# A change to a kernel

A Trainium2 kernel in raw Bass. Each change is traced through the code before it is run; then its result is given, and at the end why.

## The inputs

From the reference program:

~~~python
D_MODEL = 1024
BATCH = 1
SEQ = 256
DEPTH = 2
CHUNK = 64
N_MIXERS = 2
EPS = 1e-6
GDN_QK_HEADS = 8
GDN_V_HEADS = 16
GDN_HEAD_DIM = 128
GDN_QK_WIDTH = GDN_QK_HEADS * GDN_HEAD_DIM
GDN_V_WIDTH = GDN_V_HEADS * GDN_HEAD_DIM
GDN_CONV_CH = 2 * GDN_QK_WIDTH + GDN_V_WIDTH
GDN_IN_WIDTH = GDN_CONV_CH + GDN_V_WIDTH + 2 * GDN_V_HEADS
CONV_WIDTH = 4
FOX_HEADS = 16
FOX_HEAD_DIM = 64
FOX_WIDTH = FOX_HEADS * FOX_HEAD_DIM
FOX_IN_WIDTH = 4 * FOX_WIDTH + FOX_HEADS
Q_BLOCK = 128
N_LAYERS_A = (DEPTH + 1) // 2
N_LAYERS_B = DEPTH // 2
DEPTH_2 = 1
N_HEADS = 16
N_KV_HEADS = 2
GROUP = N_HEADS // N_KV_HEADS
HEAD_DIM = 64
WINDOW = 128
BLOCK = 128
ATTN_SCALE = 1.0 / math.sqrt(HEAD_DIM)
NEG_INF = -1e30
POOL_WINDOWS = (2, 4, 8, 16)
N_POOL_GROUPS = len(POOL_WINDOWS)
POOL_GROUP = 128
POOL_W = N_POOL_GROUPS * POOL_GROUP
Q_W = N_HEADS * HEAD_DIM
KV_W = N_KV_HEADS * HEAD_DIM
IN_W = Q_W + 2 * KV_W + POOL_W + 2 * D_MODEL
PEER_HEADS = 8
N_KEYS = 128
D_KEY = 256
def setup_inputs(seed=0):
    out = dict(first_inputs(seed))
    for name, value in second_inputs(seed + 1).items():
        if name != "x":
            out[name + "_2"] = value
    return out
def setup_inputs(seed=0):
    import zlib
    import numpy as np
    out = dict(_drawn_inputs(seed))
    spreads = {}
    factors = {'b_qn_w': 3.872, 'b_kn_w': 3.876, 'b_in_2': 2.671, 'attn_sinks_2': 6.22}
    for name, (base, spread) in spreads.items():
        noise = np.random.default_rng([zlib.crc32(name.encode()), seed]).standard_normal(out[name].shape)
        drawn = base * np.exp(spread * noise) if base else spread * noise
        out[name] = __import__('jax').numpy.asarray(drawn.astype(out[name].dtype))
    for name, factor in factors.items():
        out[name] = (out[name] * factor).astype(out[name].dtype)
    return out
~~~

## The kernel

This version passes the check below. Parts that the changes do not touch are left out, as marked.

~~~python
from contextlib import ExitStack
import concourse.bass as bass
from concourse import mybir
F32 = mybir.dt.float32
R32 = mybir.dt.float32r
B16 = mybir.dt.bfloat16
U32 = mybir.dt.uint32
ALU = mybir.AluOpType
ACT = mybir.ActivationFunctionType
AX_X = mybir.AxisListType.X
P = 128
D = 1024
KC = D // P
S = 256
TT = S // P
TW = 256
NEG = -1.0e30
GQ = 8
GV = 16
GCONV = 4096
FH = 16
FD = 64
IN_BLOCKS = 30
PH = 8
TK = 16
NK = 128
N_ADA = 8
T_AIN = N_ADA
T_AOUT = T_AIN + 24
T_BIN = T_AOUT + 8
T_BOUT = T_BIN + 16
T_CIN = T_BOUT + 4
T_PUP = T_CIN + 15
T_AUP = T_PUP + 4
T_WO = T_AUP + 4
T_WQ = T_WO + 4
T_END = T_WQ + 8
def program(nc, x, c, norm_w, ada_w, ada_b, a_w_in, a_conv_w, a_A_log, a_dt_bias, a_norm_w, a_w_out,
# ... lines 39 to 42 left out
    with ctx:
        def sb(name, shape, dt=F32):
            return ctx.enter_context(nc.sbuf_tensor(name, shape, dt))
        def sem(name):
            return ctx.enter_context(nc.semaphore(name))
        AR = sb("arena", [P, 32768])
        RAW01 = sb("raw01", [P, 2 * KC * TW])
        WHI = sb("w_hi", [P, 2, KC, TW], R32)
        WLO = sb("w_lo", [P, 2, KC, TW], R32)
        XHI = sb("x_hi", [P, KC, S], R32)
        XLO = sb("x_lo", [P, KC, S], R32)
        SMALL = sb("small", [P, 2624])
        CONDR = sb("cond_rows", [P, KC, P])
        def at(off, n, tensor=AR):
            return tensor[:, off:off + n]
        RAW = [at(0, 2048, RAW01), at(2048, 2048, RAW01), at(28672, 2048), at(30720, 2048)]
        RAW = [r.rearrange("p (k n) -> p k n", k=KC) for r in RAW]
        X = at(0, 2048).rearrange("p (a n) -> p a n", a=TT)
        GATE = at(2048, 2048).rearrange("p (l n) -> p l n", l=2)
        BLK = at(4096, 8192).rearrange("p (b t) -> p b t", t=S)
        ZB = at(12288, 4096).rearrange("p (b t) -> p b t", t=S)
        T0 = 16384
        XN = at(T0, 2048).rearrange("p (a n) -> p a n", a=TT)
        H = at(T0 + 2048, 2048).rearrange("p (k t) -> p k t", k=KC)
        JUNK = at(T0 + 4096, 2048).rearrange("p (a n) -> p a n", a=TT)
        pos = [0]
        def small(n, p=P):
            pos[0] += n
            assert pos[0] <= 2624, pos[0]
            return SMALL[0:p, pos[0] - n:pos[0]]
        ident = small(128)
        ones = small(128)
        ident16 = small(64).bitcast(B16)
        mask_s = small(128).bitcast(B16)
        mask_d = mask_s[:, 128:256]
        bd64 = small(128)
        COLS = small(238)
        NSC = small(16).rearrange("p (l k) -> p l k", l=2)
        NSH = small(16).rearrange("p (l k) -> p l k", l=2)
        eps6 = small(1)
        eps5 = small(1)
# ... lines 84 to 87 left out
        MC = small(16)
# ... lines 89 to 92 left out
        sink = small(16)
        heads16 = small(3)
        eA = small(1)
        TAILW = small(256 + 128)
        TWA = TAILW[:, 0:256].rearrange("p (k n) -> p k n", k=KC)
        TWB = TAILW[:, 256:384].rearrange("p (k n) -> p k n", k=KC)
        rowf = small(16, 1)
        iota = small(128)
        pshare = small(768)
        NGT = pshare[:, 0:32].rearrange("p (c h) -> p c h", c=2)
        BT = pshare[:, 32:64].rearrange("p (c h) -> p c h", c=2)
        EGT = pshare[:, 64:80]
        NBE = pshare[:, 80:96]
        NM = pshare[:, 96:100].rearrange("p (g a) -> p g a", g=2)
        SUMS = pshare[:, 100:104].rearrange("p (g a) -> p g a", g=2)
        ESK = pshare[:, 104:108].rearrange("p (g a) -> p g a", g=2)
        RC = pshare[:, 108:112].rearrange("p (g a) -> p g a", g=2)
        HKT = pshare.rearrange("p (a t) -> p a t", a=3)
        ps = [ctx.enter_context(nc.psum_tensor(f"ps{b}", [P, 512], F32)) for b in range(8)]
        x_in, vec_in, rows_in, bias_in = sem("x_in"), sem("vec_in"), sem("rows_in"), sem("bias_in")
        gate_in = sem("gate_in")
        raw_in = [sem(f"raw_in{s}") for s in range(4)]
        raw_free = sem("raw_free")
        hi_ready, lo_ready = sem("hi_ready"), sem("lo_ready")
# ... lines 117 to 135 left out
        def pair(name):
            return [sem(f"{name}0"), sem(f"{name}1")]
# ... lines 138 to 159 left out
            sem("hkt_ready"), sem("ohi_ready"), sem("ohj_abs"), sem("ohj_ready"), sem("g_ps"), sem("g_built"), sem("sk_T"), sem("skt_ready"),
            sem("t1_ready"))
        u_in, v_in = pair("u_in"), pair("v_in")
        (ut_ready, uth_ready, utl_ready, a_ready, gelu_done, high_ready, low_ready, v_done) = (
            sem("ut_ready"), sem("uth_ready"), sem("utl_ready"), sem("a_ready"), sem("gelu_done"),
            sem("high_ready"), sem("low_ready"), sem("v_done"))
        block = ctx.enter_context(nc.Block())
        def raw_slot(base, u):
            return (base + u) % 4
        def raw_count(base, i, u):
            n = base + u
            quads = 48 * ((n - T_WQ) // 4 + 1) if n >= T_WQ else 0
            gates = (0, 0, 32 + 16 * GQ, 32)[n % 4] if n >= T_AOUT else 0
            return 16 * i + (16 * (n // 4 + 1) + gates + quads)
        def w_slot(base, u):
            return (base - N_ADA + u) % 2
        def nth(i, g, n=1, stage=0, stages=1, more=0):
            return 2 * n * stages * i + (2 * n * stage + n * (g + 1) + more)
        def tile_no(base, i, u):
            return 4 * i + (base - N_ADA + u + 1)
        def product_no(base, i, u):
            return tile_no(base, i, u) - (8 if base >= T_BIN else 0)
        def bank(base, u):
            return ps[(base - N_ADA + u) % 2]
        def conv_col(tap, b):
            return COLS[:, tap * 32 + b:tap * 32 + b + 1]
        CW, CN, CB, CP, CMX, CFF, CAN, CQN, CKN, CC = 0, 128, 144, 174, 178, 186, 194, 195, 196, 197
        CADA = 206
        VEC_ROWS = 110
# ... lines 189 to 193 left out
        def bcast(ap, n):
            return ap.unsqueeze(1).broadcast_to([P, n, ap.shape[1]])
        off = [T0]
        def temp(n):
            off[0] += n
            assert off[0] <= T0 + 9984, off[0]
            return at(off[0] - n, n)
        def two(ap):
            return ap.rearrange("p (a b) -> p a b", a=2)
        CR = [two(at(T0 + 5120 + 512 * s_, 512)) for s_ in range(2)]
        CY = [two(at(T0 + 6144 + 512 * s_, 512)) for s_ in range(2)]
        BG = at(T0 + 10752, 512)
        TLY = AR[0:16, T0 + 9984:T0 + 10240]
        TLE = AR[0:16, T0 + 10240:T0 + 10496]
        TLL = AR[0:16, T0 + 10496:T0 + 10752]
        SQ, RN = [temp(512)], [temp(512)]
        QT, KT = temp(256), temp(256)
# ... lines 211 to 220 left out
        LMASK = at(27648, 1024)
# ... lines 222 to 225 left out
        DIAG = two(at(26624, 256))
        GATEW = [at(4096 + 2048 * u, 2048).rearrange("p (k n) -> p k n", k=KC) for u in range(4)]
# ... lines 228 to 235 left out
        NCB = at(aq + 4608, 256)
# ... lines 237 to 239 left out
        RES = at(T0 + 10240, 512)
        FNW = at(2048, 1024)
# ... lines 242 to 245 left out
        SEL = two(at(12288 + 3584, 256))
        MG = at(12288, 2048).rearrange("p (b t) -> p b t", t=S)
        PL = at(T0, 1024).rearrange("p (j t) -> p j t", j=4)
        PLb = at(T0 + 1024, 1024).rearrange("p (j t) -> p j t", j=4)
        INV = at(T0 + 2048, 1024).rearrange("p (j t) -> p j t", j=4)
        PO = at(T0 + 3072, 1024).rearrange("p (j t) -> p j t", j=4)
        WG = at(11776, 512).rearrange("p (j d) -> p j d", j=4)
        SKR = at(4096, 2048).rearrange("p (m d) -> p m d", d=P)
        SKT = at(T0 + 4096, 2048).rearrange("p (m k) -> p m k", k=P)
        QP = two(at(T0 + 6144, 1024))
        SC = at(12288, 4096).rearrange("p (h n) -> p h n", h=PH)
        o_ = T0 + 7168
        SCS, TMP = at(o_, 512), at(o_ + 512, 512)
        TV = at(o_ + 1024, 64).rearrange("p (a k) -> p a k", k=TK)
        TI = at(o_ + 1088, 64).bitcast(U32).rearrange("p (a k) -> p a k", k=TK)
        FV = at(o_ + 1152, 32).rearrange("p (a k) -> p a k", k=TK)
        FI = at(o_ + 1184, 32).bitcast(U32).rearrange("p (a k) -> p a k", k=TK)
        CAND, CTMP = two(at(o_ + 1216, 512)), two(at(o_ + 1728, 512))
        EQ = at(o_ + 2240, 1024).rearrange("p (q m) -> p q m", q=2)
        PLC = at(o_ + 3264, 64).bitcast(U32).rearrange("p (q m) -> p q m", q=2)
        PLF = ps[2][:, 0:64].rearrange("p (q m) -> p q m", q=2)
        TIF = ps[2][:, 64:128].rearrange("p (a k) -> p a k", k=TK)
        TVA = ps[2][:, 128:192].rearrange("p (a k) -> p a k", k=TK)
        ONE = ps[2][:, 192:224].rearrange("p (a k) -> p a k", k=TK)
        FVA = at(28672, 256).rearrange("p (t h k) -> p t h k", t=TT, h=PH)
        IDX = at(28928, 768).rearrange("p (a n) -> p a n", a=3)
        WSUM = at(29696, 16)
        OHJ, OHI = (RAW01[:, o:o + 2048].rearrange("p (u q n) -> p u q n", u=4, q=4) for o in (0, 2048))
        GW = AR[:, :].rearrange("p (e t) -> p e t", t=S)
        URAW = [RAW01[:, 1024 * s_:1024 * s_ + 1024] for s_ in range(2)]
        UT = [RAW01[:, 2048 + 1024 * s_:3072 + 1024 * s_] for s_ in range(2)]
        VRAW = [RAW01[:, o:o + 1024] for o in (2048, 3072, 0, 1024)]
        whf, wlf = WHI[:, :, :, :].rearrange("p s k n -> p (s k n)"), WLO[:, :, :, :].rearrange("p s k n -> p (s k n)")
        UTH, UTL = ([f[:, 1024 * s_:1024 * s_ + 1024] for s_ in range(4)] for f in (whf, wlf))
        VH, VL = UTH, UTL
        GAH, GAL = XHI[:, 0:4, :], XLO[:, 0:4, :]
        def kof(n):
            return 4 if T_PUP <= n < T_AUP else KC
        def sync_end(sp):
            sp.wait_ge(nt_row, 4)
            sp.dma_start(out.rearrange("b (a p) n -> p (b a) n", p=P), X).then_inc(out_done, 16)
            sp.wait_ge(out_done, 16)
        @block.sync
        def _(sp):
            def load(base, i, u, w, col, rows=D):
                if base + u < N_ADA + 4:
                    sp.wait_ge(raw_free, 4 * i + (base + u + 1))
                else:
                    sp.wait_ge(lo_ready, 4 * i + (base + u - N_ADA - 3))
                k = rows // P
                src = w[:, bass.ds(col, TW)].rearrange("(k p) n -> p k n", p=P)
                sp.dma_start(RAW[raw_slot(base, u)][:, 0:k, :], src).then_inc(raw_in[raw_slot(base, u)], 16)
            def ada(u):
                load(0, 0, u, ada_w[0], TW * u)
# ... lines 300 to 334 left out
            for l in range(2):
                sp.dma_start(GATE[:, l, :], ada_b[l:l + 1, 2 * D:3 * D].broadcast_to([P, D])).then_inc(bias_in, 16)
            with sp.Fori(0, 5) as i:
                for u in range(4):
# ... lines 339 to 354 left out
            for u in range(4):
                src = ada_w[1][:, 2 * D + TW * u:2 * D + TW * u + TW]
                sp.dma_start(GATEW[u], src.rearrange("(k p) n -> p k n", p=P)).then_inc(gate_in, 16)
            for kh in range(2):
                for u in range(2 if kh == 0 else 0, 4):
# ... lines 360 to 365 left out
            sp.wait_ge(x_ready, 2)
            sp.dma_start(FNW, first_final_w.unsqueeze(0).broadcast_to([P, D])).then_inc(fn_in, 16)
            with sp.Fori(0, 3) as i:
                for u in range(4):
# ... lines 370 to 380 left out
            def load_quads(u):
                sp.wait_ge(lo_ready, T_WQ + u - N_ADA - 3)
                slot = raw_slot(T_WQ, u)
                for q in range(4):
                    src = w_query[0, 256 * q:256 * q + 256, TW * u:TW * u + TW].rearrange("(k i) n -> i k n", i=32)
                    sp.dma_start(RAW[slot][32 * q:32 * q + 32, :, :], src).then_inc(raw_in[slot], 16)
            for u in range(4):
                load_quads(u)
# ... lines 389 to 393 left out
            def load_experts(u, row):
                for q in range(4):
                    src = u_experts[0, row, 256 * q:256 * q + 256].rearrange("(a j) c -> j a c", j=32)
                    sp.dma_start(URAW[u][32 * q:32 * q + 32, :].rearrange("p (a c) -> p a c", a=4), src).then_inc(u_in[u], 16)
            for u in range(2):
                load_experts(u, slice(128 * u, 128 * u + 128))
            with sp.Fori(0, 63) as i:
                for u in range(2):
                    sp.wait_ge(ut_ready, 2 * i + (u + 1))
                    load_experts(u, bass.ds(256 * i + (128 * u + 256), 128))
            sp.wait_ge(g_ps, 4 + S // 4)
            for u in range(4):
                sp.dma_start(VRAW[u], v_experts[0, 128 * u:128 * u + 128, :]).then_inc((v_in + u_in)[u], 16)
            with sp.Fori(0, 31) as i:
# ... lines 408 to 410 left out
            sp.wait_ge(low_ready, 24)
            sp.dma_start(FNW, ln_final_g.unsqueeze(0).broadcast_to([P, D])).then_inc(fn_in, 16)
            sync_end(sp)
        @block.gpsimd
        def _(pool):
            steps = [0]
            def step(ins):
                steps[0] += 1
                ins.then_inc(pool_step, 1)
                pool.wait_ge(pool_step, steps[0])
            def keep(o, base, pattern, mult, fill=0.0, op=ALU.is_ge):
                step(pool.affine_select(out=o, in_=o, compare_op=op, fill=fill, base=base, pattern=pattern,
                                        channel_multiplier=mult))
# ... lines 424 to 475 left out
            with pool.Fori(0, 32) as i:
                for e in range(4):
                    pool.wait_ge(uth_ready, 4 * i + (e + 1))
                    pool.tensor_tensor(UTL[e], UT[e % 2], UTH[e].bitcast(F32), ALU.subtract).then_inc(utl_ready, 1)
        @block.scalar
        def _(act):
            def exp_and_ln():
                act.preload_act_table_set("natural_log_exp_and_others")
            def hi(base, i, u, k=KC):
                slot = w_slot(base, u)
                act.wait_ge(raw_in[raw_slot(base, u)], raw_count(base, i, u))
                act.wait_ge(tile_done, tile_no(base, i, u))
                act.activation(WHI[:, slot, 0:k, :], RAW[raw_slot(base, u)][:, 0:k, :], ACT.Copy).then_inc(hi_ready, 1)
            def product(base, i, u):
                act.wait_ge(tile_done, tile_no(base, i, u) + 2)
            def split_half(r, half, src, k=KC):
                ks = slice(half * k // 2, (half + 1) * k // 2)
                act.activation(XHI[:, ks, :], src[:, ks, :], ACT.Copy).then_inc(xhi_ready, 1)
            def split_x(r, src, used, k=KC):
                act.wait_ge(tile_done, used + 2)
                for half in range(2):
                    split_half(r, half, src, k)
            def statistics(r, eps):
                act.wait_ge(x_ready, r + 1)
                for t in range(TT):
                    act.activation(JUNK[:, t, :], X[:, t, :], ACT.Square, accum_out=ss[:, t:t + 1]).then_inc(nt_ss, 1)
                act.wait_ge(nt_ss, 2 * r + 2)
                act.activation(lnss, ss, ACT.Ln, scale=1.0 / D, bias=eps).then_inc(nt_ln, 1)
                act.wait_ge(nt_ln, r + 1)
                act.activation(rstd, lnss, ACT.Exp, scale=-0.5).then_inc(nt_rstd, 1)
# ... lines 506 to 541 left out
            def silu(i, n):
                act.wait_ge(cv_acc, 24 * i + (6 * n + 6))
                act.activation(BLK[:, bass.ds(8 * i + 2 * n, 2), :], CY[n % 2], ACT.Silu).then_inc(cv_out, 1)
            def convolve(i, n):
                hi(T_AIN, i, n + 2)
                product(T_AIN, i, n)
                act.activation(CR[n % 2], bank(T_AIN, n)[:, :], ACT.Copy).then_inc(bank_free, 1)
                act.wait_ge(bank_free, 4 * i + (n + 3))
                for b in range(2):
                    act.activation(CY[n % 2][:, b, :], CR[n % 2][:, b, :], ACT.Copy,
                                   scale=COLS[:, bass.ds(8 * i + (2 * n + b + 96), 1)]).then_inc(cv_y, 1)
                if n:
                    silu(i, n - 1)
# ... lines 555 to 569 left out
            def squares_a(j, g):
                act.activation(SQ[g][:, 0:256], BLK[:, bass.ds(j, 1), :], ACT.Square).then_inc(g_sq, 1)
                act.activation(SQ[g][:, 256:512], BLK[:, bass.ds(j + 8, 1), :], ACT.Square).then_inc(g_sq, 1)
            def norms_a(i, more=True):
                for g in range(2):
                    act.wait_ge(g_norm, 4 * i + (2 * g + 2))
                    act.wait_ge(g_sum, 2 * i + (g + 1))
                    act.activation(RN[g], ps[6 + g][:, :], ACT.Ln, bias=eps6).then_inc(g_ln, 1)
                    if more:
                        squares_a(2 * i + (g + 2), g)
                for g in range(2):
                    act.wait_ge(g_ln, 2 * i + (g + 3))
                    act.activation(RN[g], RN[g], ACT.Exp, scale=-0.5).then_inc(g_rn, 1)
# ... lines 583 to 588 left out
            def values(j):
                for g in range(2):
                    act.activation(VS[g], BLK[:, bass.ds(2 * j + (16 + g), 1), :], ACT.Copy).then_inc(h_vs, 1)
# ... lines 592 to 662 left out
            def squares(j, first=False):
                if not first:
                    act.wait_ge(a_vt, j)
                act.activation(aSQ[:, 0:256], BLK[:, bass.ds(j, 1), :], ACT.Square).then_inc(a_sq, 1)
                act.activation(aSQ[:, 256:512], BLK[:, bass.ds(j + 8, 1), :], ACT.Square).then_inc(a_sq, 1)
                act.activation(aVS, BLK[:, bass.ds(j + 16, 1), :], ACT.Copy).then_inc(a_vs, 1)
            def norms(j):
                act.wait_ge(a_ss, j + 1)
                act.activation(aRN, ps[0][:, :], ACT.Ln, scale=1.0 / FD, bias=eps6).then_inc(a_ln, 1)
                act.wait_ge(a_ln, j + 1)
                act.activation(aRN, aRN, ACT.Exp, scale=-0.5).then_inc(a_rn, 1)
            def attention(i, it0, layer_b, more=True):
                if layer_b and more:
                    squares(i + 1)
                for g in range(2):
# ... lines 678 to 682 left out
                    if not layer_b:
                        act.activation(ESK[:, g, :], NM[:, g, :], ACT.Exp,
                                       bias=sink[:, bass.ds(2 * i + (2 * it0 - 16 + g), 1)]).then_inc(a_sk, 1)
                if layer_b and more:
                    norms(i + 1)
                for g in range(2):
                    act.wait_ge(a_tp, nth(i, g, more=2 * it0))
                    act.activation(aPT[g], ps[3 + 2 * g][:, 0:384], ACT.Copy).then_inc(a_pt, 1)
            act.wait_ge(bank_free, 2 + 24 + 16)
            squares(0, True)
# ... lines 693 to 702 left out
            def project(u0, i, u, func):
                hi(T_CIN + u0, i, u + 1, k=kof(T_CIN + u0 + u + 1) if u0 + u + 1 == 15 else KC)
                product(T_CIN + u0, i, u)
                for b in range(2):
                    blk = 8 * i + (2 * (u0 + u) + b)
                    ins = act.activation(BLK[:, bass.ds(blk, 1), :], bank(T_CIN + u0, u)[:, b * S:b * S + S], func,
                                         bias=COLS[:, bass.ds(blk + CB, 1)])
                ins.then_inc(bank_free, 1)
# ... lines 711 to 720 left out
            act.wait_ge(c_kT, 1)
            act.activation(cK, ps[6][:, :], ACT.Copy).then_inc(c_k, 1)
            for it0 in (8, 12):
                with act.Fori(0, 3) as i:
# ... lines 725 to 727 left out
            for j in range(4):
                act.activation(PO[:, j, :], ps[4 + j // 2][:, (j % 2) * S:(j % 2) * S + S], ACT.Copy,
                               scale=COLS[:, CP + j:CP + j + 1]).then_inc(c_pos, 1)
            act.wait_ge(c_pos, 4)
            split_x(6, PO, 67, k=4)
# ... lines 733 to 743 left out
            for a in range(4):
                act.wait_ge(sk_T, a + 1)
                act.activation(SKT[:, 4 * a:4 * a + 4, :], ps[2 + a][:, :], ACT.Copy).then_inc(skt_ready, 1)
            for n in range(PH):
                if n < PH - 1:
                    hi(T_WQ, 0, n + 1)
                product(T_WQ, 0, n)
                act.wait_ge(sc_ready, n + 1)
                act.activation(QP[:, n % 2, :], bank(T_WQ, n)[:, :], ACT.Copy).then_inc(bank_free, 1)
            act.preload_act_table_set("gelu_and_others")
            act.sem_inc(gelu_done, 2)
            def u_high(e0, i, k):
                e = e0 + k
                if e > 3:
                    act.wait_ge(a_ready, 4 * i + (e - 2))
                act.wait_ge(ut_ready, 4 * i + (e + 1))
                act.activation(UTH[e % 4], UT[e % 2], ACT.Copy).then_inc(uth_ready, 1)
            def gelu(e0, i, k):
                e = e0 + k
                act.wait_ge(a_ready, 4 * i + (e + 2))
                act.activation(GW[:, bass.ds(4 * i + e, 1), :], ps[e % 2][:, 0:256], ACT.Gelu).then_inc(gelu_done, 1)
            for e in range(3):
                u_high(e, 0, 0)
            u_high(3, 0, 0)
            gelu(0, 0, 0)
            for k in range(1, 4):
                u_high(3 + k, 0, 0)
                gelu(k, 0, 0)
            with act.Fori(0, 15) as i:
                for k in range(4):
                    u_high(7, i, k)
                    gelu(4, i, k)
            wgt = IDX[:, 2, :]
            act.wait_ge(pick, 1)
            act.activation(wgt, wgt, ACT.Exp).then_inc(w_exp, 1)
            act.preload_act_table_set("gelu_and_others")
            with act.Fori(0, 15) as i:
                for k in range(4):
                    u_high(67, i, k)
                    gelu(64, i, k)
            u_high(127, 0, 0)
            for k in range(4):
                gelu(124 + k, 0, 0)
            act.wait_ge(hkt_ready, 2)
            def distance(c, i):
                g = c % 4
                act.wait_ge(g_ps, 4 * i + (c + 1))
                for q in range(4):
                    ins = act.activation(OHJ[:, g, q, :], iota, ACT.Abs, bias=HKT[:, 1, bass.ds(16 * i + (4 * c + q), 1)])
                ins.then_inc(ohj_abs, 1)
            def rows_j(c, i):
                act.wait_ge(ohj_abs, 4 * i + (c + 1))
                act.activation(OHJ[:, c % 4, :, :], OHJ[:, c % 4, :, :], ACT.Relu, scale=-1.0, bias=ones[:, 0:1]).then_inc(ohj_ready, 1)
            distance(0, 0)
            with act.Fori(0, S // 16 - 1) as i:
                for c in range(4):
                    distance(c + 1, i)
                    rows_j(c, i)
            for c in range(S // 4 - 4, S // 4):
                if c < S // 4 - 1:
                    distance(c + 1, 0)
                rows_j(c, 0)
            act.wait_ge(g_built, 4 + S // 4)
            with act.Fori(0, 32) as i:
                for u in range(4):
                    act.wait_ge((v_in + u_in)[u], 16 * i + (16 if u < 2 else 16 + 64 * 64))
                    act.wait_ge(v_done, 4 * i + (u + 1))
                    act.activation(VH[u], VRAW[u], ACT.Copy).then_inc(high_ready, 1)
                    act.activation(GAH[:, u, :], GW[:, bass.ds(4 * i + u, 1), :], ACT.Copy).then_inc(high_ready, 1)
            exp_and_ln()
            statistics(5, eps5)
        @block.vector
        def _(v):
            def lo(base, i, u, k=KC):
                slot = w_slot(base, u)
                v.wait_ge(hi_ready, tile_no(base, i, u))
                v.tensor_tensor(WLO[:, slot, 0:k, :], RAW[raw_slot(base, u)][:, 0:k, :],
                                WHI[:, slot, 0:k, :].bitcast(F32), ALU.subtract).then_inc(lo_ready, 1)
            def product(base, i, u):
                v.wait_ge(tile_done, tile_no(base, i, u) + 2)
            def split_x(r, src, k=KC):
                for half in range(2):
                    ks = slice(half * k // 2, (half + 1) * k // 2)
                    v.wait_ge(xhi_ready, 2 * r + half + 1)
                    v.tensor_tensor(XLO[:, ks, :], src[:, ks, :], XHI[:, ks, :].bitcast(F32), ALU.subtract).then_inc(x_split, 1)
            def norm(r):
                if r:
                    v.wait_ge(x_ready, r + 1)
                v.wait_ge(nt_rstd, r + 1)
                for t in range(TT):
                    xn, x_ = XN[:, t, :], X[:, t, :]
                    if r == 4:
                        xn = xn.rearrange("p (k q i) -> p q k i", k=KC, q=4)
                        x_ = x_.rearrange("p (q k i) -> p q k i", k=KC, q=4)
                    v.tensor_scalar(xn, x_, rstd[:, t:t + 1], None, ALU.mult).then_inc(nt_xn, 1)
            pieces = [4]
            def residual(base, u, l):
                product(base, 0, u)
                cols = slice((u % 4) * TW, (u % 4) * TW + TW)
                if l is not None:
                    v.wait_ge(res_m, pieces[0])
                    r3 = two(RES)
                    v.tensor_tensor(r3, two(bank(base, u)[:, :]), bcast(GATE[:, l, cols], 2), ALU.mult).then_inc(bank_free, 1)
                    v.wait_ge(bank_free, product_no(base, 0, u) + 2)
                    v.tensor_tensor(X[:, :, cols], X[:, :, cols], r3, ALU.add).then_inc(res_m, 1)
                else:
                    v.tensor_tensor(X[:, :, cols], X[:, :, cols], two(bank(base, u)[:, :]), ALU.add).then_inc(bank_free, 1)
                pieces[0] += 1
            def row_norm(r, w):
                v.wait_ge(nt_rstd, r + 1)
                for t in range(TT):
                    v.scalar_tensor_tensor(X[:, t, :], X[:, t, :], rstd[:, t:t + 1], w, ALU.mult, ALU.mult).then_inc(nt_row, 1)
# ... lines 856 to 859 left out
            v.wait_ge(cond_ready, 1)
            v.tensor_copy(CONDR[:, :, :], condT.unsqueeze(2).broadcast_to([P, KC, P])).then_inc(cond_ready, 1)
            v.wait_ge(x_in, 16)
            v.sem_inc(x_ready, 1)
            norm(0)
            def modulation(l, shift, scale, n):
                bias = COLS[:, CADA + 16 * l:CADA + 16 * l + 16]
                v.tensor_tensor(NSH[:, l, :], shift, bias[:, 0:8], ALU.add).then_inc(mod_cols, 1)
                v.scalar_tensor_tensor(NSC[:, l, :], scale, 1.0, bias[:, 8:16], ALU.add, ALU.add).then_inc(mod_cols, 1)
                v.wait_ge(mod_cols, n + 2)
                v.tensor_tensor(NSC[:, l, :], NSC[:, l, :], COLS[:, CN + 8 * l:CN + 8 * l + 8], ALU.mult).then_inc(mod_cols, 1)
            for n in range(8):
# ... lines 872 to 875 left out
                v.wait_ge(ada_free, n + 3)
                v.tensor_reduce(MC[:, 2 * n:2 * n + 2], DIAG, AX_X, ALU.add).then_inc(mod_diag, 1)
            v.wait_ge(mod_diag, 8)
            v.wait_ge(cols_ready, 1)
# ... lines 880 to 885 left out
            def gates(l, banks):
                for h in range(2):
                    v.tensor_tensor(GATE[:, l, 512 * h:512 * h + 512], GATE[:, l, 512 * h:512 * h + 512], banks[h][:, :],
                                    ALU.add).then_inc(gate_ready, 1)
# ... lines 890 to 935 left out
            def begin(j):
                v.tensor_scalar(QT.unsqueeze(1), BLK[:, bass.ds(j, 1), :], 1.0, None, ALU.mult).then_inc(g_qk, 1)
                v.tensor_scalar(KT.unsqueeze(1), BLK[:, bass.ds(j + 8, 1), :], 1.0, None, ALU.mult).then_inc(g_qk, 1)
                for g in range(2):
                    v.tensor_scalar(GBh[g], BG, ident[:, bass.ds(2 * j + g, 1)], None, ALU.mult).then_inc(h_gb, 1)
# ... lines 941 to 1060 left out
            def values(j):
                v.wait_ge(a_vt, j + 1)
                for g in range(2):
                    v.tensor_copy(aVP[:, :, g, 64 * g:64 * g + 64], two(ps[7][:, 0:256])[:, :, 64 * g:64 * g + 64]).then_inc(a_vp, 1)
# ... lines 1065 to 1178 left out
            def u_turn(step, e0, i, k):
                e = e0 + k
                s_ = e % 2
                v.wait_ge(u_in[s_], 32 * step * i + 64 * (e // 2 + 1))
                v.wait_ge(utl_ready, step * i + (e + 1))
                v.transpose(UT[s_].rearrange("p (k a j) -> p a k j", k=KC, a=4),
                            URAW[s_].rearrange("p (a k i) -> p a k i", a=4, k=KC)).then_inc(ut_ready, 1)
# ... lines 1186 to 1188 left out
            with v.Fori(0, PH) as i:
                n_ = [0]
                STEPS = 47
                def step(ins):
                    n_[0] += 1
                    ins.then_inc(topk_step, 1)
                    return n_[0]
                def after(n):
                    v.wait_ge(topk_step, STEPS * i + n)
                    v.sem_inc(topk_tick, 1)
# ... lines 1199 to 1218 left out
                def between():
                    u_turn(8, 0, i, tile[0])
                    tile[0] += 1
# ... lines 1222 to 1261 left out
            wgt = IDX[:, 2, :].rearrange("p (m k) -> p m k", k=TK)
            v.tensor_tensor(wgt, fva, fva[:, :, 0:1].broadcast_to([P, TK, TK]), ALU.subtract).then_inc(pick, 1)
            for k in range(4):
                u_turn(4, 64, 0, k)
            v.wait_ge(w_exp, 1)
            v.tensor_reduce(WSUM, wgt, AX_X, ALU.add).then_inc(pick, 1)
            v.wait_ge(pick, 2)
            v.reciprocal(WSUM, WSUM).then_inc(pick, 1)
            v.wait_ge(pick, 3)
            v.tensor_tensor(wgt, wgt, WSUM.unsqueeze(2).broadcast_to([P, TK, TK]), ALU.mult).then_inc(pick, 1)
            with v.Fori(0, 9) as i:
                for k in range(4):
                    u_turn(4, 68, i, k)
            v.wait_ge(hk_T, 1)
            v.tensor_copy(HKT[:, 0, :], ps[2][:, 0:256])
            v.tensor_scalar(HKT[:, 1, :], ps[2][:, 256:512], -1.0, None, ALU.mult).then_inc(hkt_ready, 1)
            v.tensor_copy(HKT[:, 2, :], ps[3][:, 0:256]).then_inc(hkt_ready, 1)
            with v.Fori(0, 6) as i:
                for k in range(4):
                    u_turn(4, 104, i, k)
            v.wait_ge(hkt_ready, 2)
            v.sem_inc(g_built, 4)
            def rows_i(c, i):
                v.wait_ge(g_ps, 4 * i + (c + 1))
                for q in range(4):
                    tok = bass.ds(16 * i + (4 * c + q), 1)
                    ins = v.tensor_scalar(OHI[:, c % 4, q, :], iota, HKT[:, 0, tok], HKT[:, 2, tok], ALU.is_equal, ALU.mult)
                ins.then_inc(ohi_ready, 1)
            def weigh(c, i):
                v.wait_ge(g_ps, 4 * i + (c + 5))
                ga = GW[:, :, bass.ds(16 * i + 4 * c, 4)]
                v.tensor_tensor(ga, ps[c % 4][:, :].rearrange("p (e t) -> p e t", t=4), ga, ALU.mult).then_inc(g_built, 1)
            rows_i(0, 0)
            rows_i(1, 0)
            v.wait_ge(gelu_done, 2 + 128)
            with v.Fori(0, S // 16 - 1) as i:
                for c in range(4):
                    rows_i(c + 2, i)
                    weigh(c, i)
            for c in range(S // 4 - 4, S // 4):
                if c < S // 4 - 2:
                    rows_i(c + 2, 0)
                weigh(c, 0)
            v.wait_ge(g_built, 4 + S // 4)
            with v.Fori(0, 32) as i:
                for u in range(4):
# ... lines 1308 to 1310 left out
                    v.tensor_tensor(GAL[:, u, :].unsqueeze(1), GW[:, bass.ds(4 * i + u, 1), :],
                                    GAH[:, u, :].bitcast(F32).unsqueeze(1), ALU.subtract).then_inc(low_ready, 1)
            v.wait_ge(v_done, 132)
            for t in range(TT):
# ... lines 1315 to 1321 left out
        def _(pe):
            mm = pe.matmul
            x_round = [0]
            def x_halves(kk, k=KC):
                if kk % (k // 2) == 0:
                    pe.wait_ge(x_split, 2 * x_round[0] + kk // (k // 2) + 1)
# ... lines 1328 to 1353 left out
            def norm(r):
                pe.wait_ge(nt_xn, 2 * (r if r < 2 else r - 1) + 2)
                for k in range(KC):
                    for t in range(TT):
                        ins = pe.transpose(ps[2 + k // 2][:, (k % 2) * S + t * P:(k % 2) * S + t * P + P],
                                           XN[:, t, k * P:k * P + P], ident)
                    if k % 2:
                        ins.then_inc(nt_T, 1)
# ... lines 1362 to 1377 left out
            pe.wait_ge(nt_h, KC)
            mm(ps[5][:, 0:16], ones[0:1, :], rowf, start=True, stop=True).then_inc(mod_T, 1)
            for j in range(2):
                for kk in range(KC):
# ... lines 1382 to 1394 left out
            def gate_rows(w, bank, u):
                for kk in range(KC):
                    ins = mm(bank[:, (u % 2) * TW:(u % 2) * TW + TW], CONDR[:, kk, :], w[:, kk, :],
                             start=(kk == 0), stop=(kk == KC - 1))
                ins.then_inc(raw_free, 1)
# ... lines 1400 to 1407 left out
            with pe.Fori(0, GQ) as i:
                A_ = [ps[2], ps[4]]
                B_ = [ps[3], ps[5]]
# ... lines 1411 to 1510 left out
            def squares(j, first=False):
                pe.wait_ge(a_sq, 2 * j + 2)
                mm(ps[0][:, :], bd64, aSQ, start=True, stop=True).then_inc(a_ss, 1)
                pe.wait_ge(a_vs, j + 1)
                if not first:
                    pe.wait_ge(a_vp, 2 * j)
                for t in range(2):
                    ins = pe.transpose(ps[7][:, t * 128:t * 128 + 128], aVS[:, t * 128:t * 128 + 128], ident)
                ins.then_inc(a_vt, 1)
            def attention(i, it0, layer_b, vp=None, kd=None, more=True):
                K_ = aK if layer_b else kd
                V_ = aVP if layer_b else vp
# ... lines 1523 to 1527 left out
                for g in range(2):
                    L = ps[2 + 2 * g]
# ... lines 1530 to 1610 left out
            def scores(i, u):
                pe.wait_ge(bank_free, product_no(T_WQ, i, u) + 2)
                pe.wait_ge(sc_out, 4 * i + (u + 1))
                for t in range(TT):
                    for q in range(2):
                        ins = mm(ps[2 + u % 2][:, (2 * t + q) * P:(2 * t + q) * P + P], QP[:, u % 2, q * S + t * P:q * S + t * P + P],
                                 SKT[:, bass.ds(8 * i + (2 * u + q), 1), :].rearrange("p a k -> p (a k)"), start=True, stop=True)
                ins.then_inc(sc_ready, 1)
            with pe.Fori(0, 2) as i:
# ... lines 1620 to 1623 left out
                scores(i, 3)
            def hidden(e0, i, k):
                e = e0 + k
                pe.wait_ge(utl_ready, 4 * i + (e + 3))
                pe.wait_ge(gelu_done, 4 * i + (e + 1))
                for kk in range(KC):
                    for n, (w, xx) in enumerate(((UTH, XHI), (UTH, XLO), (UTL, XHI))):
                        ins = mm(ps[e % 2][:, 0:S], w[e % 4][:, kk * P:kk * P + P], xx[:, kk, :],
                                 start=(kk == 0 and n == 0), stop=(kk == KC - 1 and n == 2))
                ins.then_inc(a_ready, 1)
            pe.sem_inc(a_ready, 1)
            pe.wait_ge(bank_free, product_no(T_WQ, 1, 3) + 2)
            pe.wait_ge(sc_out, 2 + PH)
            with pe.Fori(0, 25) as i:
                for k in range(4):
                    hidden(0, i, k)
            pe.wait_ge(pick, 4)
            for a in range(3):
                for t in range(TT):
                    ins = pe.transpose(ps[2 + a // 2][:, (a % 2) * S + t * P:(a % 2) * S + t * P + P], IDX[:, a, t * P:t * P + P], ident)
            ins.then_inc(hk_T, 1)
            with pe.Fori(0, 7) as i:
                for k in range(4):
                    hidden(100, i, k)
            pe.wait_ge(gelu_done, 2 + 128)
            pe.wait_ge(hkt_ready, 2)
            pe.wait_ge(utl_ready, 2 + 128)
            pe.sem_inc(g_ps, 4)
            with pe.Fori(0, S // 16) as i:
                for u in range(4):
                    pe.wait_ge(ohi_ready, 4 * i + (u + 1))
                    pe.wait_ge(ohj_ready, 4 * i + (u + 1))
                    pe.wait_ge(g_built, 4 * i + (u + 1))
                    for q in range(4):
                        ins = mm(ps[u].rearrange("p (e t) -> p t e", t=4)[:, q, :], OHJ[:, u, q, :], OHI[:, u, q, :],
                                 start=True, stop=True, skip_group_check=True)
                    ins.then_inc(g_ps, 1)
            pe.sem_inc(v_done, 4)
            with pe.Fori(0, 32) as i:
                for u in range(4):
# ... lines 1664 to 1670 left out
_NAMES = ['x', 'c', 'norm_w', 'ada_w', 'ada_b', 'a_w_in', 'a_conv_w', 'a_A_log', 'a_dt_bias', 'a_norm_w', 'a_w_out',
# ... lines 1672 to 1674 left out
def kernel(**inputs):
# ... lines 1676 to 1680 left out
    for name in _NAMES:
        a = np.ascontiguousarray(inputs[name])
        arrays[f"in_{name}"] = a
        args.append(nc.dram_tensor(f"in_{name}", a.shape, mybir.dt.from_np(a.dtype), kind="ExternalInput").ap())
    args.append(nc.dram_tensor("out_x", (1, S, D), F32, kind="ExternalOutput").ap())
# ... lines 1686 to 1689 left out
~~~

## The check

Each version is built for the chip and then run in the instruction-level simulator with its race detector on. The run must end, and the outputs must be finite and agree with the reference within bounds. A version can fail by a data race, a semaphore race, a deadlock, NaN or inf, wrong values, a read of memory that it has not written, or a refusal by the build. The simulator fills memory that was never written with NaN and refuses most reads of bytes that still belong to an earlier tile. The race detector takes semaphore waits and drains, with what follows from them, as order. Queue order serves between TensorE's matmuls and transposes, except in the row-tile case below; on another engine it does not order a compute instruction's write after an earlier compute instruction's read, whatever the distance. It also counts as data races, when nothing orders them, two engines on one PSUM bank and 32-partition quadrant, reads included; two matmuls from different row tiles of one tiling mode into one bank and quadrant; and two Pool instructions in which different Q7 cores both read or both write the same 16 partitions, the cores being counted from each operand's start partition. A wait on an engine's compute instruction covers its earlier compute instructions. Most reads of SBUF or PSUM bytes last written under another tensor's name are refused, padding included.

## Change 1, to the kernel above

~~~diff
--- before.py
+++ after.py
@@ -23,6 +23,8 @@
 IN_BLOCKS = 30
 PH = 8
 TK = 16
+E0 = 72
+NG = 64
 NK = 128
 N_ADA = 8
 T_AIN = N_ADA
@@ -77,6 +79,10 @@
         mask_d = mask_s[:, 128:256]
         bd64 = small(128)
         COLS = small(238)
+        TAILW = small(256 + 128)
+        small(82)
+        OHI = SMALL[:, pos[0] - 1024:pos[0]].rearrange("p (u q n) -> p u q n", u=2, q=4)
+        OHJ = CONDR[:, :, :].rearrange("p (u q) n -> p u q n", u=2)
         NSC = small(16).rearrange("p (l k) -> p l k", l=2)
         NSH = small(16).rearrange("p (l k) -> p l k", l=2)
         eps6 = small(1)
@@ -93,7 +99,6 @@
         sink = small(16)
         heads16 = small(3)
         eA = small(1)
-        TAILW = small(256 + 128)
         TWA = TAILW[:, 0:256].rearrange("p (k n) -> p k n", k=KC)
         TWB = TAILW[:, 256:384].rearrange("p (k n) -> p k n", k=KC)
         rowf = small(16, 1)
@@ -110,7 +115,7 @@
         HKT = pshare.rearrange("p (a t) -> p a t", a=3)
         ps = [ctx.enter_context(nc.psum_tensor(f"ps{b}", [P, 512], F32)) for b in range(8)]
         x_in, vec_in, rows_in, bias_in = sem("x_in"), sem("vec_in"), sem("rows_in"), sem("bias_in")
-        gate_in = sem("gate_in")
+        gate_in, gelu_ps, gw_ones = sem("gate_in"), sem("gelu_ps"), sem("gw_ones")
         raw_in = [sem(f"raw_in{s}") for s in range(4)]
         raw_free = sem("raw_free")
         hi_ready, lo_ready = sem("hi_ready"), sem("lo_ready")
@@ -270,7 +275,7 @@
         FVA = at(28672, 256).rearrange("p (t h k) -> p t h k", t=TT, h=PH)
         IDX = at(28928, 768).rearrange("p (a n) -> p a n", a=3)
         WSUM = at(29696, 16)
-        OHJ, OHI = (RAW01[:, o:o + 2048].rearrange("p (u q n) -> p u q n", u=4, q=4) for o in (0, 2048))
+        GB, WT, ZERO = ps[2], ps[3][:, 0:256], ps[3][:, 256:384]
         GW = AR[:, :].rearrange("p (e t) -> p e t", t=S)
         URAW = [RAW01[:, 1024 * s_:1024 * s_ + 1024] for s_ in range(2)]
         UT = [RAW01[:, 2048 + 1024 * s_:3072 + 1024 * s_] for s_ in range(2)]
@@ -401,7 +406,9 @@
                 for u in range(2):
                     sp.wait_ge(ut_ready, 2 * i + (u + 1))
                     load_experts(u, bass.ds(256 * i + (128 * u + 256), 128))
-            sp.wait_ge(g_ps, 4 + S // 4)
+            sp.wait_ge(ut_ready, 128)
+            sp.wait_ge(uth_ready, 128)
+            sp.wait_ge(utl_ready, 2 + 128)
             for u in range(4):
                 sp.dma_start(VRAW[u], v_experts[0, 128 * u:128 * u + 128, :]).then_inc((v_in + u_in)[u], 16)
             with sp.Fori(0, 31) as i:
@@ -762,47 +769,70 @@
                 e = e0 + k
                 act.wait_ge(a_ready, 4 * i + (e + 2))
                 act.activation(GW[:, bass.ds(4 * i + e, 1), :], ps[e % 2][:, 0:256], ACT.Gelu).then_inc(gelu_done, 1)
+            def gelu_here(e0, i, k):
+                e = e0 + k
+                act.wait_ge(a_ready, 4 * i + (e + 2))
+                act.activation(ps[e % 2][:, 0:256], ps[e % 2][:, 0:256], ACT.Gelu).then_inc(gelu_ps, 1)
+            def fill_ones(n):
+                o = 256 * E0 + 1024 * n
+                act.activation(at(o, 1024).rearrange("p (a n) -> p a n", n=128), ones.unsqueeze(1).broadcast_to([P, 8, 128]),
+                               ACT.Copy).then_inc(gw_ones, 1)
+            def distance(i, c):
+                act.wait_ge(g_ps, 4 * i + (c + 3))
+                for q in range(3):
+                    ins = act.activation(OHJ[:, c % 2, q, :], iota, ACT.Abs, bias=HKT[:, 1, bass.ds(16 * i + (4 * c + q), 1)])
+                ins.then_inc(ohj_abs, 1)
+            def rows_j(i, c):
+                act.wait_ge(ohj_abs, 4 * i + (c + 1))
+                act.activation(OHJ[:, c % 2, 0:3, :], OHJ[:, c % 2, 0:3, :], ACT.Relu, scale=-1.0, bias=ones[:, 0:1]).then_inc(ohj_ready, 1)
             for e in range(3):
                 u_high(e, 0, 0)
-            u_high(3, 0, 0)
-            gelu(0, 0, 0)
-            for k in range(1, 4):
-                u_high(3 + k, 0, 0)
-                gelu(k, 0, 0)
-            with act.Fori(0, 15) as i:
+            for e in range(4):
+                u_high(e + 3, 0, 0)
+                gelu(e, 0, 0)
+            act.wait_ge(sc_out, 3 + PH)
+            with act.Fori(0, 14) as i:
                 for k in range(4):
                     u_high(7, i, k)
                     gelu(4, i, k)
+            for e in range(60, 62):
+                u_high(e + 3, 0, 0)
+                gelu(e, 0, 0)
+                fill_ones(e - 60)
             wgt = IDX[:, 2, :]
             act.wait_ge(pick, 1)
             act.activation(wgt, wgt, ACT.Exp).then_inc(w_exp, 1)
             act.preload_act_table_set("gelu_and_others")
-            with act.Fori(0, 15) as i:
+            for e in range(62, 65):
+                u_high(e + 3, 0, 0)
+                gelu(e, 0, 0)
+                fill_ones(e - 60)
+            act.wait_ge(pick, 4)
+            for e, n in ((65, (5,)), (66, (6,)), (67, (7, 8)), (68, (9,)), (69, (11, 12)), (70, (13, 10)), (71, ())):
+                u_high(e + 3, 0, 0)
+                gelu(e, 0, 0)
+                for m in n:
+                    if m == 10:
+                        act.wait_ge(hk_T, 1)
+                    fill_ones(m)
+                if e == 71:
+                    act.wait_ge(hkt_ready, 2)
+                    distance(0, 0)
+                    rows_j(0, 0)
+            def slot(i, k, high=True):
+                distance(i, k + 1)
+                if high:
+                    u_high(E0 + 3, i, k)
+                rows_j(i, k + 1)
+                gelu_here(E0, i, k)
+            with act.Fori(0, 13) as i:
                 for k in range(4):
-                    u_high(67, i, k)
-                    gelu(64, i, k)
-            u_high(127, 0, 0)
-            for k in range(4):
-                gelu(124 + k, 0, 0)
-            act.wait_ge(hkt_ready, 2)
-            def distance(c, i):
-                g = c % 4
-                act.wait_ge(g_ps, 4 * i + (c + 1))
-                for q in range(4):
-                    ins = act.activation(OHJ[:, g, q, :], iota, ACT.Abs, bias=HKT[:, 1, bass.ds(16 * i + (4 * c + q), 1)])
-                ins.then_inc(ohj_abs, 1)
-            def rows_j(c, i):
-                act.wait_ge(ohj_abs, 4 * i + (c + 1))
-                act.activation(OHJ[:, c % 4, :, :], OHJ[:, c % 4, :, :], ACT.Relu, scale=-1.0, bias=ones[:, 0:1]).then_inc(ohj_ready, 1)
-            distance(0, 0)
-            with act.Fori(0, S // 16 - 1) as i:
-                for c in range(4):
-                    distance(c + 1, i)
-                    rows_j(c, i)
-            for c in range(S // 4 - 4, S // 4):
-                if c < S // 4 - 1:
-                    distance(c + 1, 0)
-                rows_j(c, 0)
+                    slot(i, k)
+            for k in range(52, 56):
+                slot(0, k, k == 52)
+            for c in range(57, NG):
+                distance(0, c)
+                rows_j(0, c)
             act.wait_ge(g_built, 4 + S // 4)
             with act.Fori(0, 32) as i:
                 for u in range(4):
@@ -1269,39 +1299,62 @@
             v.reciprocal(WSUM, WSUM).then_inc(pick, 1)
             v.wait_ge(pick, 3)
             v.tensor_tensor(wgt, wgt, WSUM.unsqueeze(2).broadcast_to([P, TK, TK]), ALU.mult).then_inc(pick, 1)
-            with v.Fori(0, 9) as i:
-                for k in range(4):
-                    u_turn(4, 68, i, k)
+            for k in range(4):
+                u_turn(4, 68, 0, k)
             v.wait_ge(hk_T, 1)
+            v.memset(ZERO, 0.0)
             v.tensor_copy(HKT[:, 0, :], ps[2][:, 0:256])
             v.tensor_scalar(HKT[:, 1, :], ps[2][:, 256:512], -1.0, None, ALU.mult).then_inc(hkt_ready, 1)
-            v.tensor_copy(HKT[:, 2, :], ps[3][:, 0:256]).then_inc(hkt_ready, 1)
-            with v.Fori(0, 6) as i:
-                for k in range(4):
-                    u_turn(4, 104, i, k)
+            v.sem_inc(hkt_ready, 1)
             v.wait_ge(hkt_ready, 2)
             v.sem_inc(g_built, 4)
-            def rows_i(c, i):
-                v.wait_ge(g_ps, 4 * i + (c + 1))
+            def rows_i(i, c):
+                v.wait_ge(g_ps, 4 * i + (c + 3))
                 for q in range(4):
                     tok = bass.ds(16 * i + (4 * c + q), 1)
-                    ins = v.tensor_scalar(OHI[:, c % 4, q, :], iota, HKT[:, 0, tok], HKT[:, 2, tok], ALU.is_equal, ALU.mult)
-                ins.then_inc(ohi_ready, 1)
-            def weigh(c, i):
+                    v.scalar_tensor_tensor(OHI[:, c % 2, q, :], iota, HKT[:, 0, tok], WT[:, tok].broadcast_to([P, NK]), ALU.is_equal, ALU.mult)
+                v.scalar_tensor_tensor(OHJ[:, c % 2, 3, :], iota, HKT[:, 1, tok], ZERO, ALU.add, ALU.is_equal).then_inc(ohi_ready, 1)
+            def weigh(i, c):
                 v.wait_ge(g_ps, 4 * i + (c + 5))
                 ga = GW[:, :, bass.ds(16 * i + 4 * c, 4)]
-                v.tensor_tensor(ga, ps[c % 4][:, :].rearrange("p (e t) -> p e t", t=4), ga, ALU.mult).then_inc(g_built, 1)
+                v.tensor_tensor(ga, GB[:, :].rearrange("p (e t) -> p e t", t=4), ga, ALU.mult).then_inc(g_built, 1)
+            def weigh_tile(i, k):
+                e = E0 + k
+                v.wait_ge(gelu_ps, 4 * i + (k + 1))
+                v.wait_ge(g_built, 4 * i + (k + 5))
+                tile_ = GW[:, bass.ds(4 * i + e, 1), :]
+                v.tensor_tensor(tile_, ps[e % 2][:, 0:256].unsqueeze(1), tile_, ALU.mult).then_inc(gelu_done, 1)
             rows_i(0, 0)
-            rows_i(1, 0)
-            v.wait_ge(gelu_done, 2 + 128)
-            with v.Fori(0, S // 16 - 1) as i:
-                for c in range(4):
-                    rows_i(c + 2, i)
-                    weigh(c, i)
-            for c in range(S // 4 - 4, S // 4):
-                if c < S // 4 - 2:
-                    rows_i(c + 2, 0)
-                weigh(c, 0)
+            for k in range(4):
+                u_turn(4, E0, 0, k)
+            v.wait_ge(gw_ones, 14)
+            v.wait_ge(gelu_done, 2 + E0)
+            def slot(i, k, turn=True):
+                if k:
+                    v.wait_ge(gelu_done, 4 * i + (E0 + k + 1))
+                    weigh(i, k - 1)
+                if turn:
+                    u_turn(4, E0 + 4, i, k)
+                if k:
+                    weigh_tile(i, k - 1)
+                rows_i(i, k + 1)
+            slot(0, 0)
+            with v.Fori(0, 12) as i:
+                for k in range(1, 5):
+                    slot(i, k)
+            for k in range(49, 52):
+                slot(0, k)
+            for k in range(52, 56):
+                slot(0, k, False)
+            v.wait_ge(gelu_done, E0 + 57)
+            weigh(0, 55)
+            weigh_tile(0, 55)
+            for c in range(56, NG):
+                if c + 1 < NG:
+                    rows_i(0, c + 1)
+                if c == 56:
+                    v.wait_ge(gelu_done, 2 + 128)
+                weigh(0, c)
             v.wait_ge(g_built, 4 + S // 4)
             with v.Fori(0, 32) as i:
                 for u in range(4):
@@ -1634,7 +1687,7 @@
             pe.sem_inc(a_ready, 1)
             pe.wait_ge(bank_free, product_no(T_WQ, 1, 3) + 2)
             pe.wait_ge(sc_out, 2 + PH)
-            with pe.Fori(0, 25) as i:
+            with pe.Fori(0, 17) as i:
                 for k in range(4):
                     hidden(0, i, k)
             pe.wait_ge(pick, 4)
@@ -1642,22 +1695,24 @@
                 for t in range(TT):
                     ins = pe.transpose(ps[2 + a // 2][:, (a % 2) * S + t * P:(a % 2) * S + t * P + P], IDX[:, a, t * P:t * P + P], ident)
             ins.then_inc(hk_T, 1)
-            with pe.Fori(0, 7) as i:
+            pe.sem_inc(g_ps, 4)
+            for k in range(4):
+                hidden(68, 0, k)
+            pe.wait_ge(hkt_ready, 2)
+            def route(i, c):
+                pe.wait_ge(ohi_ready, 4 * i + (c + 1))
+                pe.wait_ge(ohj_ready, 4 * i + (c + 1))
+                pe.wait_ge(g_built, 4 * i + (c + 4))
+                for q in range(4):
+                    ins = mm(GB.rearrange("p (e t) -> p t e", t=4)[:, q, :], OHJ[:, c % 2, q, :], OHI[:, c % 2, q, :],
+                             start=True, stop=True, skip_group_check=True)
+                ins.then_inc(g_ps, 1)
+            with pe.Fori(0, 14) as i:
                 for k in range(4):
-                    hidden(100, i, k)
-            pe.wait_ge(gelu_done, 2 + 128)
-            pe.wait_ge(hkt_ready, 2)
-            pe.wait_ge(utl_ready, 2 + 128)
-            pe.sem_inc(g_ps, 4)
-            with pe.Fori(0, S // 16) as i:
-                for u in range(4):
-                    pe.wait_ge(ohi_ready, 4 * i + (u + 1))
-                    pe.wait_ge(ohj_ready, 4 * i + (u + 1))
-                    pe.wait_ge(g_built, 4 * i + (u + 1))
-                    for q in range(4):
-                        ins = mm(ps[u].rearrange("p (e t) -> p t e", t=4)[:, q, :], OHJ[:, u, q, :], OHI[:, u, q, :],
-                                 start=True, stop=True, skip_group_check=True)
-                    ins.then_inc(g_ps, 1)
+                    hidden(E0, i, k)
+                    route(i, k)
+            for c in range(56, NG):
+                route(0, c)
             pe.sem_inc(v_done, 4)
             with pe.Fori(0, 32) as i:
                 for u in range(4):
~~~

### Trace

1. The diff in order.
 - Constants `E0 = 72`, `NG = 64`.
 - SMALL: `TAILW` moves up, `small(82)` is added, `OHI` overlays SMALL, `OHJ` overlays CONDR.
 - Semaphores `gelu_ps`, `gw_ones`.
 - `GB` is bank 2; `WT` and `ZERO` lie in bank 3; the RAW01 one-hots go.
 - SP: the first V loads wait on ut/uth/utl instead of g_ps.
 - ScalarE: `gelu_here`, `fill_ones`, a new `sc_out` wait, one-hots between gelus.
 - VectorE: PSUM weights, `weigh_tile`, interleaved slots.
 - TensorE: hidden 0–67, transposes, hidden 68–71, then `hidden`/`route` pairs.

2. Overlay. Through COLS, pos is 128+128+64+128+128+238 = 814; TAILW gives 1198 and the pad 1280. `OHI` covers 256..1280, so `ident` and `ones` stay, while ident16, masks, bd64, COLS and TAILW are overwritten. Their printed uses all precede the experts. Names remain SMALL and CONDR, so no foreign-name read arises. CONDR holds 8×128 values, exactly u=2, q=4. The SMALL total of 2624 cannot be formed, because some `small` lines are left out.

3. Are the new operands legal? `scalar_tensor_tensor(OHI..., iota, HKT[:, 0, tok], WT[:, tok]...)` has one PSUM tensor; the Trainium skill's PSUM page allows VectorE at most one. The OHJ form likewise has only `ZERO` in PSUM. `weigh` and `weigh_tile` each pair one PSUM input with SBUF GW. `gelu_here` writes fp32 to PSUM. All are legal.

4. Who writes WT and ZERO? The transposes put a=2 in `ps[3][:, 0:256]`; `v.memset(ZERO, 0.0)` follows `hk_T`. `hkt_ready` reaches 2 from the HKT[1] instruction plus `v.sem_inc`. A sequencer increment alone proves nothing about completion, but 2 cannot be met without the instruction's own increment, which covers the memset and HKT[0] before it. HKT[2] has no reader left. Bank 3 is then VectorE's alone until the V phase.

5. Does `fill_ones` hit live bytes? Fill n starts at 18432+1024n.
 - n=0,1: H. n=2,3: SKT. n=4: QP. TensorE has read these before the hidden tiles (H only through its splits in XHI and XLO), and ScalarE's `a_ready` waits cover that.
 - n=5..8: SCS through PLC, after `pick` 4.
 - n=9, 12, 13: old LMASK and RAW space. n=11: WSUM, whose last reader raises pick to 4.
 - n=10: 28672..29696, FVA and IDX. It runs after `act.wait_ge(hk_T, 1)`, so the transposes have read IDX.
 Fourteen fills end at 32768, and VectorE waits for `gw_ones` 14 before any weigh. No overlap remains unordered.

6. The exp moves earlier: is there a cycle? Before `pick` 1 ScalarE has reached `u_high(64)`; VectorE issues pick 1 and then turns 64..67. Turn 66 needs UTL 64, available. Turn 67 needs UTL 65, from `u_high(65)` after the exp, which needs only pick 1. Then `pick` 4 follows `w_exp`. It closes.

7. Start of the pairs. `rows_i(0,0)` needs g_ps 3; TensorE adds 4. Turn 75 needs utl 76, tile 73, from `u_high(73)` at e=70. At e=71, `u_high(74)` needs turn 74, already permitted. VectorE then waits gelu_done 74 = 2+72, so only ScalarE increments can meet it and VectorE's begin afterwards. No semaphore race follows.

8. Trip k=0,1. `hidden(72)` needs gelu_done 73; `route(0)` needs ohi 1, ohj 1, g_built 4, giving g_ps 5. ScalarE runs `distance(1)` at g_ps 4, `u_high(75)`, `rows_j(1)`, `gelu_here(72)`. VectorE slot 1 waits gelu_done 74, weighs group 0 at g_ps 5, turns 77 (UTL 75), and runs `weigh_tile(0)` at gelu_ps 1 and g_built 5. `hidden(74)` waits gelu_done 75, so bank 0 is free of both readers.

9. Middle, k=20. VectorE waits gelu_done 93, meaning tile 90 is done; `weigh(19)` needs g_ps 24, route 19. Turn 96 needs UTL 94, from ScalarE slot 19. `weigh_tile(19)` needs gelu_ps 20 and g_built 24, so tile 91 is touched after weigh 19. `route(20)` needs g_built 24, so bank 2 is never written under a read. `rows_i(21)` needs g_ps 24, so the double-buffered one-hot is free. The multiplications commute: early groups multiply ones, later groups multiply gelu values.

10. End. ScalarE's loop covers k 0..51 and k=52 issues `u_high(127)`. VectorE turns reach 76+51 = 127. `weigh(0,55)` waits 129, tile 126; group 56 waits 130. Routes 56..63 take g_ps to 68, and 64 weighs take g_built to 68, which both V-phase waits name.

11. V loads. RAW01 now holds only URAW and UT. ut_ready 128 covers URAW reads and UT writes; uth 128 and utl 130 cover UT reads. u_in totals 64×64 = 4096, and the shared V increments start after all turns. UTH overwrites wait g_built 68, reached through the last route and hence every hidden. V banks follow `low_ready`, hence all VectorE PSUM reads.

12. `act.wait_ge(sc_out, 3 + PH)` asks for 11. TensorE's score n waits n+1 on two alternating banks, consistent with a starting credit of 2, and `pe.wait_ge(sc_out, 2 + PH)` needs 10. Is there an eleventh increment? No printed line increments sc_out; the lines are left out. If the total were 10, ScalarE would stop after gelu 3 and the kernel would hang. The wait falls where gelu moves from X's first half (tiles 0–3) to its second (4–7), so an extra increment tied to saving X is conceivable. This stays open; an unseen producer cannot be declared absent.

13. Weighing. Printed buffers, banks, trip counts and arithmetic close. The riskiest new access is `weigh_tile` against `weigh` on shared GW, closed by its `g_built` wait and the following `gelu_done` wait. The residual risk is a hang at sc_out 11, followed by the unseen SMALL total. The forecast is a pass, with deadlock as the main alternative.

Verdict before the run: it passes the check (chance of passing: 69 in 100).

### Result

The version passed the check. It also gave the right result on a Trainium2 chip.

## Why change 1 passed

A near version failed with a data race:

~~~text
RaceCondition: Single-core race (core 0)
READ(arena) without proper synchronization with prior op WRITE(arena) which is DVE instruction #1541, but this READ is only synchronized with DVE instructions through #1534.
Prior Instruction I-4181 : DVE TensorTensor out=[dt.float32@arena_set:R[DVE_tmp_4186][[32768, 128], [256, 128], [1, 4]]] in=[dt.float32@ps2_set:[[512, 128], [1, 512]], dt.float32@arena_set:R[DVE_tmp_4186][[32768, 128], [256, 128], [1, 4]]] op=AluOpType.mult  update:S[g_built]++1
[cut]
~~~

From that version to this one:

~~~diff
--- before.py
+++ after.py
@@ -1322,6 +1322,5 @@
                 e = E0 + k
                 v.wait_ge(gelu_ps, 4 * i + (k + 1))
-                if k > 0:
-                    v.wait_ge(g_built, 4 * i + (k + 4))
+                v.wait_ge(g_built, 4 * i + (k + 5))
                 tile_ = GW[:, bass.ds(4 * i + e, 1), :]
                 v.tensor_tensor(tile_, ps[e % 2][:, 0:256].unsqueeze(1), tile_, ALU.mult).then_inc(gelu_done, 1)
@@ -1348,4 +1347,5 @@
             for k in range(52, 56):
                 slot(0, k, False)
+            v.wait_ge(gelu_done, E0 + 57)
             weigh(0, 55)
             weigh_tile(0, 55)
~~~

The weak point is two VectorE updates of GW in one slot, with at most the transpose of `u_turn` between them. `weigh(i, k - 1)` writes four columns of all 128 tiles. `weigh_tile(i, k - 1)` then reads and rewrites one whole tile, and the two cross in four columns. The passing line is `v.wait_ge(g_built, 4 * i + (k + 5))`: `g_built` starts from a credit of 4 and weigh k brings it to k + 5, so the tile update waits for its own group's weigh.

The near version waited for `k + 4`, which is weigh k - 1, and only `if k > 0`. Its message names a prior DVE TensorTensor with a `[[32768, 128], [256, 128], [1, 4]]` output and `g_built` update. That is `weigh`, inside a loop, since the offset is a register. The reader is cut off, but the code leaves only `weigh_tile`: other groups' weighs touch other columns, and the V phase waits for `g_built` 68. The numbers fit `weigh_tile(0, 0)`, which had no `g_built` wait: seven instructions before `weigh(0, 0)` is turn 75, which turn 77's wait for UTL 75 covers. The prior operation updates `g_built`, so the added `gelu_done` wait before `weigh(0, 55)` answers a different pair: `weigh_tile(0, 54)` raises `gelu_done` to 129, which is `E0 + 57`.

The deciding rule is in the message, and the Trainium skill's VectorE page agrees: the DRAIN does not make a same-engine read after a write safe. The chip result was right for this version; no chip run of the near version is shown.

The trace in hindsight. The forecast was right. Step 9 decided it: "weigh_tile(19) needs gelu_ps 20 and g_built 24". Recounted, weigh 19 raises `g_built` to 4 + 20 = 24, so the wait covers it. Step 13 names the same pair as the riskiest access, as the near version's message bears out.

The result settles step 12: `sc_out` reaches 11, though no printed line increments it. It also settles the SMALL total that step 2 left open; the build accepted it. Step 5's "TensorE has read these" rests, for H, on left-out lines: no printed line reads H by that name. Step 11's V-bank ordering by `low_ready` also rests on left-out lines.

To carry over. When two VectorE instructions on one buffer are interleaved and their regions cross, check that the second is ordered, by a wait or an explicit drain, after the very one before it, not only after its predecessor.
